# A change to a kernel

A Trainium2 kernel in Tile. Each change is traced through the code before it is run; then its result is given, and at the end why.

## The inputs

From the reference program:

~~~python
D_MODEL = 1024
BATCH = 1
SEQ = 512
DEPTH = 2
GRID_W = 64
CTX_LEN = 256
HEAD_DIM = 64
NA_HEADS = 6
NA_DIM = NA_HEADS * HEAD_DIM
NA_ROWS = 8
NA_COLS = 16
NA_QBLOCK = 16
NA_KSPAN = 32
HG_HEADS = 6
HG_DK = 64
HG_DV = 64
HG_DIM = HG_HEADS * HG_DV
HG_CHUNK = 64
CONV_DIM = 256
CONV_WIDTH = 3
MIX_DIM = NA_DIM + HG_DIM + CONV_DIM
N_EXPERTS = 16
EXPERT_DIM = 512
EC_CAPACITY_FACTOR = 2
ROPE_BASE = 10000.0
NORM_EPS = 1e-6
N_MOD = 6
N_A_LAYERS = DEPTH // 2
N_B_LAYERS = DEPTH - N_A_LAYERS
A_HEADS = D_MODEL // (2 * HEAD_DIM)
A_VDIM = 2 * HEAD_DIM
A_QK_WIDTH = A_HEADS * 2 * HEAD_DIM
A_V_WIDTH = A_HEADS * A_VDIM
B_HEADS = D_MODEL // HEAD_DIM
B_WIDTH = B_HEADS * HEAD_DIM
FFN_HIDDEN = 256 * ((8 * D_MODEL // 3 + 255) // 256)
BLOCK_Q = 128
NUM_BUCKETS = 32
MAX_DISTANCE = 128
N_MOD_2 = 9
EPS = 1e-6
_drawn_inputs = setup_inputs
def setup_inputs(seed=0):
    out = dict(first_inputs(seed))
    for name, value in second_inputs(seed + 1).items():
        if name != "x":
            out[name + "_2"] = value
    return out
def setup_inputs(seed=0):
    import zlib
    import numpy as np
    out = dict(_drawn_inputs(seed))
    spreads = {}
    factors = {'na_q_norm': 8.0,
     'na_k_norm': 8.0,
     'na_rpb': 6.395,
     'hg_norm': 3.269,
     'norm_g_2': 7.381,
     'a_lambda_2': 37.638,
     'a_subln_g_2': 25.517,
     'kv_ada_b_2': 7.976,
     'kv_norm_g_2': 8.0,
     'final_g_2': 8.079}
    for name, (base, spread) in spreads.items():
        noise = np.random.default_rng([zlib.crc32(name.encode()), seed]).standard_normal(out[name].shape)
        drawn = base * np.exp(spread * noise) if base else spread * noise
        out[name] = jnp.asarray(drawn.astype(out[name].dtype))
    for name, factor in factors.items():
        out[name] = (out[name] * factor).astype(out[name].dtype)
    return out
~~~

## The kernel

This version passes the check below. Parts that the changes do not touch are left out, as marked.

~~~python
import math
from contextlib import ExitStack, contextmanager
import numpy as np
import concourse.bass as bass
import concourse.tile as tile
from concourse import mybir
F32 = mybir.dt.float32
F32R = mybir.dt.float32r
I32 = mybir.dt.int32
BF16 = mybir.dt.bfloat16
AF = mybir.ActivationFunctionType
OP = mybir.AluOpType
AX = mybir.AxisListType
D, T, TC, KD = 1024, 512, 256, 8
TA = T + TC
CHUNKS = (8, 7, 7)
NEG = -1.0e30
KSTART = (0, 8, 24, 32)
EPS = 1e-6
LATER = 8000
def vec_layout():
    off, n = {}, 0
# ... lines 23 to 40 left out
VEC, NVEC = vec_layout()
class Slots:
    def __init__(self, pool, bufs):
        self.pool, self.bufs = pool, bufs
    def tile(self, shape, dtype, tag, name=None, bufs=None):
        return self.pool.tile(list(shape), dtype, tag=tag, name=name or tag, bufs=bufs or self.bufs[tag])
class Net:
    def __init__(self, tc, es, a, out):
        self.tc, self.nc, self.a, self.out = tc, tc.nc, a, out
        self.n = 0
        self.background, self.last, self.due = [], None, 0
        self.thread = "f", "small"
        self.cp = es.enter_context(tc.tile_pool(name="cp", bufs=1))
        self.sp = es.enter_context(tc.tile_pool(name="sp", bufs=1))
        self.rp = es.enter_context(tc.tile_pool(name="rp", bufs=2))
        self.wp = es.enter_context(tc.tile_pool(name="wp", bufs=3))
        self.gp = es.enter_context(tc.tile_pool(name="gp", bufs=2))
        self.ap = Slots(es.enter_context(tc.tile_pool(name="ap", bufs=1)), {"h": 16, "c": 24, "x": 8})
    def mark(self, label):
        pass
    @contextmanager
    def phase(self, name, sb, ps):
        with self.tc.tile_pool(name=name, bufs=1, reuse_waits="tile") as s, self.psum(name, ps):
            old, self.tp = getattr(self, "tp", None), Slots(s, sb)
            yield
            self.tp = old
    @contextmanager
    def psum(self, name, ps):
        if not ps:
            yield
            return
        with self.tc.tile_pool(name=name + "ps", bufs=1, space=bass.MemoryType.PSUM, reuse_waits="tile") as p:
            old, self.pp = getattr(self, "pp", None), Slots(p, ps)
            yield
            self.pp = old
    def later(self, by=LATER):
        return self.tc.high_priority(offset=-by)
    def bank(self, tag=None):
        return self.pp.tile([128, 512], F32, tag or self.thread[0])
    @contextmanager
    def on(self, psum, small):
        old, self.thread = self.thread, (psum, small)
        yield
        self.thread = old
    def tmp(self, tag, n=T, dtype=F32, name=None):
        return (self.tp if tag in self.tp.bufs else self.ap).tile([128, n], dtype, tag, name)
    def raw(self, src):
        t = self.rp.tile([128, 2048], F32, tag="raw", name="raw")
        n = src.shape[-1]
        self.nc.sync.dma_start(t[:, :n], src)
        return t[:, :n]
    def const(self, name, shape, src=None):
        t = self.cp.tile(list(shape), F32, name=name)
        if src is not None:
            self.nc.sync.dma_start(t, src)
        return t
    def small(self, w=8):
        tag = self.thread[1]
        return self.sp.tile([128, 16], F32, tag=tag, name=tag, bufs={"small": 20, "hsmall": 10}[tag])[:, :w]
    def vec(self, name, i=0, w=1):
        o, _ = VEC[name]
        return self.vecs[:, o + i:o + i + w]
    def consts(self):
        nc, a = self.nc, self.a
        self.vecs = self.const("vecs", (128, NVEC), a["vecs"])
        self.ident = self.const("ident", (128, 128), a["ident"])
        self.halves = self.const("halves", (128, 2), a["halves"])
        self.ones = self.cp.tile([128, 1], F32, name="ones")
        nc.vector.memset(self.ones, 1.0)
        self.junk = self.cp.tile([128, 512], BF16, name="junk")
        self.mods = {}
    def cond(self, name):
        cb = self.gp.tile([128, D], F32, tag="cb", name="cb", bufs=2)
        src = self.a[name]
        def load():
            self.paced(self.nc.gpsimd.dma_start(cb, bass.AP(tensor=src.tensor, offset=src.offset, ap=[[0, 128], [1, D]])), True)
            self.nc.scalar.activation(cb, cb, AF.Silu)
            yield
        return cb, load()
    def gemv(self, wT, tiles, targets):
        nc = self.nc
        before = None
        for t in list(tiles) + [None]:
            if t is not None:
                g = self.gp.tile([128, D], F32, tag="g", name="g")
                self.paced(nc.gpsimd.dma_start(g, wT[t]), t - tiles[0] < 2)
            if before is not None:
                for cb, dst, bias in targets:
                    at = dst[:, before[1]:before[1] + 1]
                    w = self.junk.shape[-1]
                    part = self.sp.tile([128, 2], F32, tag="part", name="part", bufs=4)
# ... lines 132 to 143 left out
    def paced(self, ins, wait=False):
        if self.last is not None:
            self.tc.add_manual_dep(ins.ins, self.last.ins.name, mybir.DependencyInfo(
                mybir.DependencyClass.Sync if wait else mybir.DependencyClass.NoSync, mybir.DependencyReason.DATA), reason="paced")
    def fill(self, n):
        self.due += n
        while self.due >= 1 and self.background:
            try:
                next(self.background[0])
                self.due -= 1
            except StopIteration:
                self.background.pop(0)
        self.due %= 1
    def drain(self, *jobs):
        while any(j in self.background for j in jobs):
            self.fill(1)
    def first_mods(self):
# ... lines 161 to 166 left out
        for k in range(KD):
            w = self.tmp("slab", 2 * D)
            nc.sync.dma_start(w, self.a["mod0"][k])
            for j in range(4):
# ... lines 171 to 181 left out
    def split(self, src, nk):
        hi, lo = [], []
        for k0 in range(0, nk, 4):
            n = min(4, nk - k0)
            wh = self.wp.tile([128, 4, 128], F32R, tag="wh", name="wh")
            wl = self.wp.tile([128, 4, 128], F32R, tag="wl", name="wl")
            self.split_act(src[:, k0:k0 + n], wh[:, :n], wl[:, :n])
            hi += [wh[:, k] for k in range(n)]
            lo += [wl[:, k] for k in range(n)]
        return hi, lo
    def split_act(self, src, hi, lo):
        self.nc.scalar.activation(hi, src, AF.Copy)
        self.nc.vector.tensor_tensor(lo, src, hi.bitcast(F32), op=OP.subtract)
    def mm3(self, out, w, h, ks, first=True, last=True):
        nc = self.nc
        (wh, wl), (hh, hl) = w, h
        ks = list(ks)
        for k in ks:
            nc.tensor.matmul(out, wh[k], hh[k], start=(first and k == ks[0]), stop=False)
            nc.tensor.matmul(out, wh[k], hl[k], start=False, stop=False)
            self.last = nc.tensor.matmul(out, wl[k], hh[k], start=False, stop=(last and k == ks[-1]))
# ... lines 203 to 215 left out
    def newton(self, y, v):
        nc = self.nc
        w = v.shape[-1]
        nc.vector.tensor_scalar(y.bitcast(I32), v.bitcast(I32), -0.5, 1597463007.0, op0=OP.mult, op1=OP.add)
        t = self.small(w)
        for _ in range(3):
            nc.vector.tensor_mul(t, y, y)
            nc.vector.scalar_tensor_tensor(t, t, -0.5, v, op0=OP.mult, op1=OP.mult)
            nc.vector.scalar_tensor_tensor(y, t, 1.5, y, op0=OP.add, op1=OP.mult)
# ... lines 225 to 238 left out
    def spread(self, y, paced=False):
        nt = y.shape[-1]
        r = self.bank()[:, :nt * 128]
        for i in range(nt):
            t = self.nc.tensor.transpose(r[:, i * 128:(i + 1) * 128], y[:, i:i + 1].to_broadcast([128, 128]), self.ident)
            if paced:
                self.paced(t)
        return r
    def stats(self, x):
        st = {}
        for k in range(KD):
            self.sq_add(st, x[k], k)
        return st
    def normed(self, x, r, A, B, split=True, pool=None, tag=None):
# ... lines 253 to 256 left out
        for k in range(KD):
            if split:
                d = self.tmp("t", n)
                nc.vector.scalar_tensor_tensor(d, x[k], A[:, k:k + 1], r, op0=OP.mult, op1=OP.mult)
                hi, lo = pool.tile([128, n], F32R, tag), pool.tile([128, n], F32R, tag)
# ... lines 262 to 264 left out
            else:
                hi = pool.tile([128, n], F32, tag)
# ... lines 267 to 270 left out
    def mod_scale(self, w, sc):
        t = self.cp.tile([128, KD], F32, name=f"ms{self.n}")
        self.n += 1
        self.nc.vector.scalar_tensor_tensor(t, sc, 1.0, w, op0=OP.add, op1=OP.mult)
        return t
    def residual(self, x, k, p, gate, st):
        self.nc.vector.scalar_tensor_tensor(x[k], p, gate[:, k:k + 1], x[k], op0=OP.mult, op1=OP.add)
        if st is not None:
            self.sq_add(st, x[k], k)
    def transposed(self, dst, src, n, tag=None):
        nc = self.nc
        p = self.bank(tag)
        for j in range(n):
            nc.tensor.transpose(p[:, j * 128:(j + 1) * 128], src[:, j * 128:(j + 1) * 128], self.ident)
        nc.scalar.activation(dst, p[:, :n * 128].rearrange("p (j m) -> p j m", m=128), AF.Copy)
    def split_mix(self, mix):
        hh, hl = [None] * KD, [None] * KD
        for k in range(KD):
            hh[k], hl[k] = self.ap.tile([128, T], F32R, "h"), self.ap.tile([128, T], F32R, "h")
            self.split_act(mix[k], hh[k], hl[k])
        return hh, hl
    def project(self, w, nf, h, evac, ks=range(KD)):
        for f2 in range(nf // 2):
            r = self.raw(w[f2]).rearrange("p (e k m) -> p e k m", e=2, k=8)
            for e in range(2):
                ws = self.split(r[:, e], 8)
                b = self.bank("m")
                self.mm3(b, ws, h, ks)
                evac(2 * f2 + e, b)
                self.fill(self.rate)
                yield
    def mixer_consts(self):
        a = self.a
        for n, shape in (("rot", (128, 128)), ("cos", (128, T)), ("sin", (128, T)), ("namask", (128, 3, 32)),
                         ("finemask", (128, 6, 32))):
            t = self.tp.pool.tile(list(shape), F32, name=n)
            self.nc.sync.dma_start(t, a[n])
            setattr(self, n, t)
    def lower_bounds(self):
        nc = self.nc
        self.lb = {}
        for dr in range(2):
# ... lines 313 to 315 left out
            t = self.cp.tile([128, 16], F32, name=f"lb{dr}")
# ... lines 317 to 326 left out
    def mixers(self, l, h, hc):
# ... lines 328 to 334 left out
        def take(n):
            self.mark(f"w_in{l}")
            with self.later():
                for _ in range(n):
                    next(cols)
        for p in range(3):
            take(5)
            self.mark(f"hgrn{l}{p}")
            with self.on("s", "hsmall"):
                self.hgrn(l, p, hg[p], mix, mixc, need)
            take(3)
# ... lines 346 to 350 left out
    def mix_in(self, l, h, hc, na, hg, cv, mix, mixc, need):
        nc = self.nc
        w = self.a[f"w_in{l}"]
        for f2 in range(15):
            raw = self.raw(w[f2]).rearrange("p (e k m) -> p e k m", e=2, k=8)
            for e in range(2):
                n, p = ORDER[2 * f2 + e]
                ctx = need or n in ("nk", "nv", "hf", "hb", "hi")
                with self.later(-LATER - 400 if l + f2 + e == 0 else -1000):
                    ws = self.split(raw[:, e], 8)
                b, bc = self.bank("m"), self.bank("m")[:, :TC] if ctx else None
                for ks in (range(4), range(4, 8)):
                    for o, v in ((b, h), (bc, hc)):
                        if o is not None:
                            self.mm3(o, ws, v, ks, ks[0] == 0, ks[-1] == 7)
                if n[0] == "n":
                    for key, s in (("l", b), ("c", bc)):
# ... lines 368 to 454 left out
    def na_bias_load(self, l, p):
        nb = self.tp.tile([128, 2, 265], F32, "nb")
        w = self.a[f"rpb{l}"]
        for r in range(8):
            self.nc.sync.dma_start(
                nb[16 * r:16 * r + 16],
                bass.AP(tensor=w.tensor, offset=w.offset + 2 * p * 520 + r * 31, ap=[[1, 16], [520, 2], [1, 265]]))
        return nb
    def na_bias(self, nb, e, v):
        s = nb[:, e, 8 * v:8 * v + 249]
        view = bass.AP(tensor=s.tensor, offset=s.offset + 7 * 31 + 31, ap=[s.ap[0], [-31, 8], [-1, 32]])
        t = self.tp.tile([128, 8, 32], F32, "bias")
        self.nc.vector.tensor_tensor(t, view, self.namask[:, v].unsqueeze(1).to_broadcast([128, 8, 32]), op=OP.add)
        return t
    def na_attention(self, l, p, d, mix, mixc, need):
# ... lines 470 to 474 left out
        m = mix[p] = self.ap.tile([128, T], F32, "x", "mix")
        mv = m.rearrange("p (r j c) -> p j r c", r=8, j=4)
        def scores(j):
            v = (0, 1, 1, 2)[j]
            S = []
# ... lines 480 to 520 left out
    def ctx_attention(self, p, d, mixc):
        nc = self.nc
        P = {}
        m = mixc[p] = self.ap.tile([128, TC], F32, "c", "mixc")
        def scores(i):
            qs = slice(128 * i, 128 * i + 128)
            for e in range(2):
                es = slice(64 * e, 64 * e + 64)
                b = self.bank()[:, :TC]
                nc.tensor.matmul(b, d["nq", "o"][es, qs], d["nk", "o"][es], start=True, stop=True)
                t, sm = self.tmp("ne", TC), self.small(4)
                nc.vector.tensor_reduce(sm[:, 0:1], b, axis=AX.X, op=OP.max, negate=True)
                nc.scalar.activation(t, b, AF.Exp, bias=sm[:, 0:1], accum_out=sm[:, 1:2])
                nc.vector.reciprocal(sm[:, 2:3], sm[:, 1:2])
                nc.vector.tensor_scalar(t, t, sm[:, 2:3], None, op0=OP.mult)
                P[i, e] = t
# ... lines 537 to 554 left out
    def conv(self, l, n, p, b, bc, d, mix, mixc):
        nc = self.nc
        o, _ = VEC[f"conv_w{l}"]
        for key, s in (("l", b), ("c", bc)):
# ... lines 559 to 564 left out
            elif n == "cu":
                z = d[key]
                nc.vector.tensor_mul(z, z, s)
                y = self.ap.tile([128, m], F32, "x" if key == "l" else "c", "mix")
# ... lines 569 to 576 left out
    def hg_gates(self, l, p, S):
# ... lines 578 to 585 left out
        if l:
            for dr in range(2):
                A, C, CA = self.lb[dr]
# ... lines 589 to 591 left out
            for dr in range(2):
                A, C, CA = self.lb[dr]
# ... lines 594 to 603 left out
        if l:
            for dr in range(2):
                C = self.lb[dr][1][:, p:p + 1]
                nc.scalar.activation(ls[:, dr], z[:, dr], AF.Exp, bias=C)
            C = [self.lb[dr][1][:, p:p + 1] for dr in range(2)]
# ... lines 609 to 616 left out
    def hgrn(self, l, p, d, mix, mixc, need):
# ... lines 618 to 620 left out
        m = mix[3 + p] = self.ap.tile([128, T], F32, "x", "mix")
        o = [None, m[:, :256], m[:, 256:]]
        segs, gs = [m], [d["hg"][:, TC:]]
        if need:
            o[0] = mixc[3 + p] = self.ap.tile([128, TC], F32, "c", "mixc")
            segs, gs = [m, o[0]], [d["hg"][:, TC:], d["hg"][:, :TC]]
        dk = self.small(12).rearrange("p (s c) -> p s c", s=2)
        nc.scalar.activation(dk, tot, AF.Exp)
        vt = self.tmp("hvt", TA).rearrange("p (c m) -> p c m", c=6)
        self.transposed(vt[:, :2], d["hi"][:, :TC], 2)
        self.transposed(vt[:, 2:], d["hi"][:, TC:], 4)
        kv = kv.rearrange("p (s c m) -> p s c m", s=2, c=6)
        for g in range(3):
            self.hg_sums(g, S, tot, vt, kv)
        orders = ((0, 1, 2, 3, 4, 5), (1, 0, 5, 4, 3, 2))
        for dr in range(2):
            od = orders[dr]
            for i in range(1, 5):
                nc.vector.scalar_tensor_tensor(kv[:, dr, od[i]], kv[:, dr, od[i - 1]], dk[:, dr, od[i]:od[i] + 1],
                                               kv[:, dr, od[i]], op0=OP.mult, op1=OP.add)
        for g in range(0 if need else 1, 3):
            sl = slice(256 * g, 256 * g + 256)
            qt = self.tmp("t1").rearrange("p (s t) -> p s t", s=2)
            nc.scalar.activation(qt[:, 0], S[:, 1, sl], AF.Exp)
            self.hg_rest(qt[:, 1], tot[:, 1], S[:, 2], g)
            nc.vector.tensor_tensor(qt, qt, q[:, sl].unsqueeze(1).to_broadcast([128, 2, 256]), op=OP.mult)
            sc = self.hg_scores(g, q, S, ks)
            po = self.bank()[:, :256]
            for e in range(2):
                es = slice(64 * e, 64 * e + 64)
                first = True
                for i in range(2):
                    c, cs = 2 * g + i, slice(128 * i, 128 * i + 128)
                    ops = [(vt[:, c, es], sc[:, e, i])]
                    for dr in range(2):
                        if c != orders[dr][0]:
                            before = orders[dr][orders[dr].index(c) - 1]
                            ops.append((kv[es, dr, before], qt[es, dr, cs]))
                    for lhsT, rhs in ops:
                        nc.tensor.matmul(po[es, cs], lhsT, rhs, start=first, stop=False, skip_group_check=True)
                        first = False
            nc.scalar.activation(o[g], po, AF.Copy)
        for s, g, rb in zip(segs, gs, self.head_rstd(segs, 64, "hx")):
            nc.vector.scalar_tensor_tensor(s, s, self.vec(f"hg_norm{l}"), rb, op0=OP.mult, op1=OP.mult)
            nc.vector.tensor_mul(s, s, g)
    def hg_rest(self, dst, tot, c, g):
        for i in range(2):
            n = 2 * g + i
            self.nc.scalar.activation(dst[:, 128 * i:128 * i + 128], c[:, 128 * n:128 * n + 128], AF.Exp, scale=-1.0,
                                      bias=tot[:, n:n + 1])
    def hg_sums(self, g, S, tot, vt, kv):
        nc = self.nc
        sl = slice(256 * g, 256 * g + 256)
        pk = self.bank()
        ke = self.tmp("t1").rearrange("p (s t) -> p s t", s=2)
        self.hg_rest(ke[:, 0], tot[:, 0], S[:, 0], g)
        nc.scalar.activation(ke[:, 1], S[:, 3, sl], AF.Exp)
        for dr in range(2):
            for i in range(2):
                nc.tensor.transpose(pk[:, (2 * dr + i) * 128:(2 * dr + i + 1) * 128], ke[:, dr, i * 128:(i + 1) * 128],
                                    self.ident)
        kt = self.tmp("kt").rearrange("p (c m) -> p c m", c=4)
        nc.scalar.activation(kt, pk.rearrange("p (c m) -> p c m", c=4), AF.Copy)
        pv = self.bank()
        for dr in range(2):
            for i in range(2):
                for e in range(2):
                    es = slice(64 * e, 64 * e + 64)
                    nc.tensor.matmul(pv[es, (2 * dr + i) * 64:(2 * dr + i + 1) * 64], kt[:, 2 * dr + i, es],
                                     vt[:, 2 * g + i, es], start=True, stop=True)
        nc.vector.tensor_copy(kv[:, :, 2 * g:2 * g + 2], pv[:, :256].rearrange("p (s c m) -> p s c m", s=2, c=2))
    def hg_scores(self, g, q, S, ks):
        nc = self.nc
        R = [self.bank()[:, :256].rearrange("p (i m) -> p i m", i=2) for _ in range(2)]
        fine = [self.bank()[:, :384].rearrange("p (i l t) -> p i l t", i=2, t=32) for _ in range(2)]
        g0 = 256 * g
        pairs = [(i, e, slice(64 * e, 64 * e + 64)) for i in range(2) for e in range(2)]
        for lv, b in enumerate((64, 32, 16, 8, 4, 2, 1)):
            x = self.tmp("hx").rearrange("p (s t) -> p s t", s=2)
            at = lambda t, off, step, last=1: bass.AP(tensor=t.tensor, offset=t.offset + off,
                                                      ap=[t.ap[0], [step, 2], [2 * b, 128 // b], [last, b]])
            r = TA + g0 + b
            nc.vector.tensor_tensor(at(x, b, 256), at(S, 3 * TA + g0 + b, -2 * TA), at(S, r + TA, -TA - 1, 0),
                                    op=OP.subtract)
            nc.vector.tensor_tensor(at(x, 0, 256), at(S, r - 1, TA + 1, 0), at(S, g0, 2 * TA), op=OP.subtract)
            nc.scalar.activation(x, x, AF.Exp)
            nc.vector.tensor_mul(x[:, 1], x[:, 1], q[:, g0:g0 + 256])
            for i, e, es in pairs:
                for u in range(0, 128, max(32, min(128, 2 * b))):
                    n = max(32, min(128, 2 * b))
                    us, ws = slice(u, u + n), slice(128 * i + u, 128 * i + u + n)
                    out = R[e][us, i, us] if b >= 32 else fine[e][us, i, lv - 2]
                    nc.tensor.matmul(out, x[es, 0, ws], x[es, 1, ws], start=True, stop=True)
        for i, e, es in pairs:
            for u in range(0, 128, 32):
                ws = slice(g0 + 128 * i + u, g0 + 128 * i + u + 32)
                nc.tensor.matmul(fine[e][u:u + 32, i, 5], ks[es, ws], q[es, ws], start=True, stop=True)
        t = self.tmp("sc").rearrange("p (e i m) -> p e i m", i=2, e=2)
        dg = self.tmp("dg", 128).rearrange("p (e i m) -> p e i m", i=2, e=2)
        for e in range(2):
            nc.scalar.activation(t[:, e], R[e], AF.Copy)
            f = self.tmp("kt", 384).rearrange("p (i l t) -> p i l t", i=2, t=32)
            nc.vector.tensor_tensor(f, fine[e], self.finemask.unsqueeze(1).to_broadcast([128, 2, 6, 32]), op=OP.mult)
            nc.vector.tensor_reduce(dg[:, e], f.rearrange("p i l t -> p i t l"), axis=AX.X, op=OP.add)
        for u in range(0, 128, 32):
            us = slice(u, u + 32)
            nc.vector.tensor_copy(t[us, :, :, us], dg[us])
        return t
    def mix_out(self, l, mix, mixc):
        nc, a = self.nc, self.a
        h = self.split_mix(mix)
        ws = [self.slab(a[f"w_out{l}"][f2]).rearrange("p (e k m) -> p e k m", e=2, k=8) for f2 in range(4)]
        x = self.load_x(a["scratch_x"] if l else a["xT"], T, (0, 1, 2, 3, 4, 6, 7, 5), nc.scalar)
        r = self.route_start(l, x, "lat", 64, a["scratch_h"], "f")
        for f in range(8):
            b = self.bank("m")
            self.mm3(b, self.split(ws[f // 2][:, f % 2], 8), h, (0, 1, 2, 3, 4, 6, 7, 5))
            self.residual(x, f, b, self.mods["lat", l][:, 16:24], r["st"])
            self.route_part(r, f)
        self.route(r)
        if l:
            return x, None, [r]
        cx = self.load_x(a["ctxT"], TC)
        rc = self.route_start(l, cx, "ctx", 32, a["scratch_c"], "r")
        for f in range(8):
            b = self.bank("m")[:, :TC]
            for k in range(8):
                nc.tensor.matmul(b, ws[f // 2][:, f % 2, k], mixc[k], start=(k == 0), stop=(k == 7))
            self.residual(cx, f, b, self.mods["ctx", l][:, 16:24], rc["st"])
            self.route_part(rc, f)
        self.route(rc)
        return x, cx, [r, rc]
    def load_x(self, src, n, ks=range(KD), queue=None):
        out = [None] * KD
        for k in ks:
            out[k] = self.ap.tile([128, n], F32, "x" if n == T else "c")
            (queue or self.nc.sync).dma_start(out[k], src[k])
        return out
    def moe_consts(self):
        a = self.a
        def const(name, shape):
            t = self.tp.pool.tile(list(shape), F32, name=name)
            self.nc.sync.dma_start(t, a[name])
            return t
        self.iota = const("iota", (128, T))
        self.tokens = const("tokens", (128, 4))
        self.slots = {c: const(f"slots{c}", (128, 128)) for c in (64, 32)}
        self.own = {c: const(f"own{c}", (128, 128 // c)) for c in (64, 32)}
    def slab(self, src):
        self.nslab += 1
        if self.nslab % 2:
            return self.raw(src)
        t = self.tmp("raw2", 2048)
        self.nc.sync.dma_start(t, src)
        return t
    def route_start(self, l, x, name, cap, scratch, tag):
        nc = self.nc
        n = x[0].shape[-1]
        m = self.mods[name, l]
        local = lambda nm, shape, dt=F32: self.tp.pool.tile(list(shape), dt, name=f"{nm}{n}")
        A, B = self.mod_scale(self.vec(f"norm2_w{l}", 0, 8), m[:, 32:40]), m[:, 24:32]
        wr, wa = local("wr", (128, 8, 16)), local("wa", (128, 8, 16))
        nc.sync.dma_start(wr, self.a[f"router{l}"])
        nc.vector.tensor_tensor(wa, wr, A.unsqueeze(2).to_broadcast([128, 8, 16]), op=OP.mult)
        p = self.bank(tag)
        for k in range(KD):
            nc.tensor.matmul(p[:, 64:80], B[:, k:k + 1].to_broadcast([128, 128]), wr[:, k],
                             start=(k == 0), stop=False, skip_group_check=True)
        return dict(x=x, gate=m[:, 40:48], cap=cap, scr=scratch, tag=tag, A=A, B=B, wa=wa, p=p, local=local, st={}, out={})
    def route_part(self, r, k):
        nc, x = self.nc, r["x"][k]
        nt = x.shape[-1] // 128
        for i in range(nt):
            nc.tensor.matmul(r["p"][:, i * 16:(i + 1) * 16], x[:, i * 128:(i + 1) * 128], r["wa"][:, k],
                             start=False, stop=(k == KD - 1 and i == nt - 1), skip_group_check=True)
        t = self.tmp("xg", 128 * nt).rearrange("p (i m) -> p i m", m=128)
        self.transposed(t, x, nt, tag=r["tag"])
        nc.sync.dma_start(r["scr"].rearrange("(i p) (k m) -> k p i m", p=128, m=128)[k], t)
    def route(self, r):
        nc = self.nc
        n, cap, p, tag, local = r["x"][0].shape[-1], r["cap"], r["p"], r["tag"], r["local"]
        nt, ne = n // 128, 128 // cap
        y = self.inv_rms(r["st"], tag)
        aux = local("aux", (128, nt, 18))
        nc.vector.tensor_copy(aux[:, :, 0], self.tokens[:, :nt])
        nc.vector.tensor_copy(aux[:, :, 1], y)
        aff = aux[:, :, 2:]
        bw = self.small(16)
        nc.vector.tensor_copy(bw, p[:, 64:80])
        for i in range(nt):
            nc.vector.scalar_tensor_tensor(aff[:, i], p[:, i * 16:(i + 1) * 16], y[:, i:i + 1], bw, op0=OP.mult, op1=OP.add)
        mx, sm = self.small(nt), self.small(nt)
        bc = lambda t: t.unsqueeze(2).to_broadcast([128, nt, 16])
        nc.vector.tensor_reduce(mx, aff, axis=AX.X, op=OP.max)
        nc.vector.tensor_tensor(aff, aff, bc(mx), op=OP.subtract)
        nc.scalar.activation(aff, aff, AF.Exp)
        nc.vector.tensor_reduce(sm, aff, axis=AX.X, op=OP.add)
        nc.vector.reciprocal(mx, sm)
        nc.vector.tensor_tensor(aff, aff, bc(mx), op=OP.mult)
        pt = self.bank(tag)[:16, :n]
        for i in range(nt):
            nc.tensor.transpose(pt[:, i * 128:(i + 1) * 128], aff[:, i], self.ident)
        wk, cum, one = (self.tmp("t" if n == T else "c", n)[:16] for _ in range(3))
        nc.vector.tensor_copy(wk, pt)
        nc.vector.memset(one, 1.0)
        m8 = self.small(8)[:16]
        for _ in range(cap // 8):
            nc.vector.max(m8, wk)
            nc.vector.match_replace(wk, m8, wk, -1.0)
        nc.vector.tensor_scalar(wk, wk, 0.0, None, op0=OP.is_lt)
        nc.vector.tensor_tensor_scan(cum, one, wk, 0.0, OP.mult, OP.add)
        nc.vector.tensor_mul(cum, cum, wk)
        ps = self.bank(tag)
        for i in range(nt):
            nc.tensor.transpose(ps[:, i * 16:(i + 1) * 16], cum[:, i * 128:(i + 1) * 128], self.ident[:16, :16])
        slot = local("slot", (128, nt, 16))
        nc.vector.tensor_copy(slot, ps[:, :16 * nt].rearrange("p (i e) -> p i e", e=16))
        ng = 16 // ne
        idx, got, val = local("idx", (128, ng), I32), local("got", (128, ng, 2)), local("val", (128, ng))
        one = self.slots[cap].rearrange("p (e c) -> p e c", e=ne)
        own = self.own[cap]
        for g in range(ng):
# ... lines 843 to 855 left out
    def gather(self, r, qd):
        cap = r["cap"]
        ng = cap // 32
        units = []
        for g in range(ng):
            gg = qd * ng + g
            t = self.tmp("row", D)
            self.nc.gpsimd.indirect_dma_start(out=t, out_offset=None, in_=r["scr"],
                                              in_offset=bass.IndirectOffsetOnAxis(ap=r["idx"][:, gg:gg + 1], axis=0))
            units.append(dict(r=r, cap=cap, row=t, e0=g * (128 // cap), idf=r["got"][:, gg, 0:1],
                              rstd=r["got"][:, gg, 1:2], val=r["val"][:, gg:gg + 1]))
        return units
    def moe(self, l, sets):
        nc, a = self.nc, self.a
        def turn(units):
            for u in units:
                u["xg"] = []
                A, B = u["r"]["A"], u["r"]["B"]
# ... lines 874 to 890 left out
        def weights(src, pieces=False):
            if not pieces:
                t = self.slab(src)
                return [t[:, e * 512:(e + 1) * 512] for e in range(4)]
            out = []
            for e in range(4):
                out.append(self.ap.tile([128, 512], F32, "h"))
                nc.sync.dma_start(out[e], src[:, e * 512:(e + 1) * 512])
            return out
        def combine(units, last):
            for r in sets:
                n = r["x"][0].shape[-1]
                mine = [u for u in units if u["r"] is r]
                for d in range(KD):
                    b = self.bank()[:, :n]
                    ops = [(u["o"][d // 4][q][:, (d % 4) * 128:(d % 4 + 1) * 128], u["oh"]) for u in mine for q in range(2)]
                    for i, (lhsT, rhs) in enumerate(ops):
                        nc.tensor.matmul(b, lhsT, rhs, start=(i == 0), stop=(i == len(ops) - 1))
                    self.residual(r["x"], d, b, r["gate"], r["out"] if last else None)
# ... lines 910 to 912 left out
        before = None
        for qd in range(4):
# ... lines 915 to 934 left out
            for half in range(2):
# ... lines 936 to 940 left out
                for u, b in zip(units, acc):
                    t = self.tmp("t")
                    nc.scalar.activation(t, b, AF.Copy, scale=u["val"])
                    hi, lo = self.ap.tile([128, T], F32R, "h"), self.ap.tile([128, T], F32R, "h")
# ... lines 945 to 952 left out
    def expert_mm(self, u, out, xg, w, start, stop):
        cap = u["cap"]
        for e in range(128 // cap):
            es = slice(e * cap, (e + 1) * cap)
            self.nc.tensor.matmul(out[es], xg[:, es], w[u["e0"] + e], start=start, stop=stop)
    def ffn(self, i, h, gate, st):
        nc, x = self.nc, self.x
        w_in, w_out = self.a["ffn_in"][i], self.a["ffn_out"][i]
        f0, o0 = 0, 0
        for c, nf in enumerate(CHUNKS):
            hh, hl = [], []
            for f in range(f0, f0 + nf):
                r = self.raw(w_in[f]).rearrange("p (g k m) -> p g k m", g=2, k=8)
                p = []
                for g in range(2):
# ... lines 968 to 979 left out
            for d2 in range(4):
                n = 2 * nf * 128
                r = self.raw(w_out[o0 + d2 * n * 128:o0 + (d2 + 1) * n * 128].rearrange("(p n) -> p n", p=128))
                r = r.rearrange("p (e k m) -> p e k m", e=2, k=nf)
                for e in range(2):
# ... lines 985 to 991 left out
    def half_gate(self, l, j):
        t = self.cp.tile([128, KD], F32, name=f"gt{l}{j}")
        self.nc.vector.tensor_scalar(t, self.mods["ada", l][:, (3 * j + 2) * 8:(3 * j + 3) * 8], 0.5, None, op0=OP.mult)
        return t
    def norm2(self, l, j, r):
        m = self.mods["ada", l]
        sh, sc = m[:, 24 * j:24 * j + 8], m[:, 24 * j + 8:24 * j + 16]
        return self.normed(self.x, r, self.mod_scale(self.vec(f"norm_g{l}{j}", 0, 8), sc), sh)
    @contextmanager
    def ffn_phase(self):
        with self.phase(f"ffn{self.n}", {"t": 4, "acc": 1, "e": 18, "junk": 1}, {"m": 4, "f": 4}):
            old, self.junk = self.junk, self.tmp("junk", D, BF16)
            yield
            self.junk = old
    def block2(self, h):
        nc, x = self.nc, self.x
        self.mark("b2 00")
        with self.ffn_phase():
            st = {}
            with self.later():
                self.toeplitz_rows()
            self.ffn(0, h, self.half_gate(0, 0), st)
# ... lines 1014 to 1016 left out
        self.rate = 0
        with self.phase("diff", {"t": 3, "acc": 1, "qk": 6, "vs": 2, "bias": 2, "e": 6, "w": 2, "o": 2, "oa": 1, "lp": 1,
                                 "mix": 8},
                        {"m": 2, "f": 6}):
# ... lines 1021 to 1024 left out
        with self.tc.tile_pool(name="kvp", bufs=1) as kvp:
            kp = Slots(kvp, {"k": 8})
            with self.ffn_phase():
                self.mark("b2 02")
                st, self.rate = {}, 2
# ... lines 1030 to 1042 left out
            self.mark("forget")
            with self.phase("forget", {"t": 3, "acc": 1, "q": 8, "fk": 3, "e": 4, "w": 3, "mix": 8}, {"m": 2, "f": 6}):
                self.b2_consts()
                st = {}
                self.forgetting(h, k, v, self.mods["ada", 1][:, 40:48], st)
                h = self.norm2(1, 2, self.spread(self.inv_rms(st)))
        self.mark("b2 12")
        with self.ffn_phase():
            st = {}
            self.ffn(3, h, self.half_gate(1, 2), st)
# ... lines 1053 to 1057 left out
    def b2_consts(self):
        self.causal = self.tp.pool.tile([128, T], F32, name="causal")
        self.nc.sync.dma_start(self.causal, self.a["causal"])
# ... lines 1061 to 1073 left out
    def toeplitz(self, h):
        nc, s = self.nc, self.a["scratch_rows"]
        g = self.tmp("vs")
        nc.sync.dma_start(g, bass.AP(tensor=s.tensor, offset=s.offset + h * 640, ap=[[1, 128], [1, T]]))
        t = self.tmp("bias")
        nc.vector.tensor_add(t, g[:, ::-1], self.causal)
        return t
    def diff_consts(self):
# ... lines 1082 to 1091 left out
        nlam = self.cp.tile([128, 1], F32, name="nlam")
        li = 0.8 - 0.6 * math.exp(-0.3 * 0)
        nc.vector.tensor_scalar(nlam, lv[:, 2:3], li, None, op0=OP.subtract)
        g8 = self.cp.tile([128, 1], F32, name="g8")
        nc.vector.tensor_scalar(g8, self.vec("subln"), 1.0 - li, None, op0=OP.mult)
        return nlam, g8
    def diff_attention(self, h, gate, st):
# ... lines 1099 to 1101 left out
        def evac(f, b):
# ... lines 1103 to 1105 left out
            else:
# ... lines 1107 to 1112 left out
                for u in range(2):
                    v = self.ap.tile([128, 2, 128], F32, "c", "vt")
# ... lines 1115 to 1121 left out
        for n in range(len(units) + ahead):
            if n < len(units):
                hd, i = units[n]
                if i == 3:
                    with self.later():
                        for _ in range(3):
                            next(cols)
# ... lines 1129 to 1160 left out
    def diff_values(self, i, w, vt, o):
        nc = self.nc
        wt = self.tmp("w").rearrange("p (j m) -> p j m", j=4)
        self.transposed(wt[:, :i + 1], w, i + 1)
        b = self.bank()
        for j in range(i + 1):
            nc.tensor.matmul(b[:, :128], wt[:, j], vt[j // 2][:, j % 2], start=(j == 0), stop=(j == i))
        nc.scalar.activation(o, b[:, :128], AF.Copy)
# ... lines 1169 to 1185 left out
    def out_project(self, w, mix, gate, st):
        self.mark("o_proj")
        for _ in self.project(w, 8, self.split_mix(mix), lambda f, b: self.residual(self.x, f, b, gate, st)):
            pass
    def shared_kv(self, h, kp):
        nc, a = self.nc, self.a
        fb = self.bank()
        fw = self.raw(a["fgate"]).rearrange("p (k m) -> p k m", k=8)
        w = ([], [])
        for k0 in (0, 4):
            t = [self.wp.tile([128, 4, 128], F32R, tag=n, name=n) for n in ("wh", "wl")]
            for s, ws in zip(t, w):
                nc.vector.memset(s.bitcast(I32), 0)
                ws += [s[:, k] for k in range(4)]
            self.split_act(fw[:, k0:k0 + 4], t[0][:, :, :16], t[1][:, :, :16])
        self.mm3(fb, w, h, range(KD))
# ... lines 1202 to 1209 left out
        self.Fq = self.cp.tile([128, 4, 16], F32, name="Fq")
# ... lines 1211 to 1215 left out
        def evac(f, b):
            if f < 8:
                t = kp.tile([128, T], F32, "k")
# ... lines 1219 to 1227 left out
            for u in range(2):
                v = self.ap.tile([128, 2, 128], F32, "c", "vt")
# ... lines 1230 to 1234 left out
    def forgetting(self, h, k, v, gate, st):
        nc, a, x = self.nc, self.a, self.x
        q = []
        def evac(f, b):
            q.append(self.tmp("q"))
            nc.scalar.activation(q[f], b, AF.Copy, scale=0.125)
        cols = self.project(a["b_q"], 8, h, evac)
        mask = self.causal
        mix, fk, P, po = [], {}, {}, {}
        def scores(p, i):
            n, qs = 128 * (i + 1), slice(128 * i, 128 * (i + 1))
            banks = []
            for e in range(2):
                es = slice(64 * e, 64 * e + 64)
                b = self.bank()
                nc.tensor.matmul(b[:, :n], q[p][es, qs], k[p][es, :n], start=True, stop=True)
                banks.append(b)
            for e, b in enumerate(banks):
                hd = 2 * p + e
                t, sm = self.tmp("e"), self.small(4)
                nc.vector.scalar_tensor_tensor(t[:, :n], fk[p, e][:, :n], self.Fq[:, i, hd:hd + 1], b[:, :n],
                                               op0=OP.subtract, op1=OP.subtract, reverse1=True)
                nc.vector.tensor_tensor_reduce(t[:, :n], t[:, :n], mask[:, 384 - 128 * i:512], 1.0, -3.0e38,
                                               OP.add, OP.max, sm[:, 0:1])
                nc.vector.tensor_scalar(sm[:, 1:2], sm[:, 0:1], -1.0, None, op0=OP.mult)
                nc.scalar.activation(t[:, :n], t[:, :n], AF.Exp, bias=sm[:, 1:2], accum_out=sm[:, 2:3])
                nc.vector.reciprocal(sm[:, 3:4], sm[:, 2:3])
                nc.vector.tensor_scalar(t[:, :n], t[:, :n], sm[:, 3:4], None, op0=OP.mult)
                P[p, i, e] = t
        def values(p, i):
            if i == 3:
                po[p] = self.bank()
            qs = slice(128 * i, 128 * (i + 1))
            pt = []
            for e in range(2):
                t = self.tmp("w").rearrange("p (j m) -> p j m", j=4)
                self.transposed(t[:, :i + 1], P.pop((p, i, e)), i + 1)
                pt.append(t)
            for j in range(i + 1):
                for e in range(2):
                    es = slice(64 * e, 64 * e + 64)
                    nc.tensor.matmul(po[p][es, qs], v[p][j // 2][:, j % 2, es], pt[e][:, j],
                                     start=(i == 3 and j == 0), stop=(i == 0 and j == i), skip_group_check=True)
            if i == 0:
                mix.append(self.tmp("mix"))
                nc.scalar.activation(mix[p], po[p], AF.Copy)
        units = [(p, i) for p in range(8) for i in (3, 2, 1, 0)]
        for n in range(len(units) + 1):
            if n < len(units):
                p, i = units[n]
                if i == 3:
                    with self.later():
                        next(cols)
                    for e in range(2):
                        b = self.bank()
                        for j in range(4):
                            nc.tensor.transpose(b[:, j * 128:(j + 1) * 128],
                                                self.Fq[:, j, 2 * p + e:2 * p + e + 1].to_broadcast([128, 128]), self.ident)
                        fk[p, e] = self.tmp("fk")
                        nc.scalar.activation(fk[p, e], b, AF.Copy)
                scores(p, i)
            if n:
                values(*units[n - 1])
        self.out_project(a["b_o"], mix, gate, st)
    def norm1(self, l, n, x, r):
        m = self.mods[n, l]
        return self.normed(x, r, self.mod_scale(self.vec(f"norm1_w{l}", 0, 8), m[:, 8:16]), m[:, 0:8])
    def run(self):
        nc, a = self.nc, self.a
        for l in range(2):
            for n in ("lat", "ctx"):
                self.mods[n, l] = self.cp.tile([128, 48], F32, name=f"m{n}{l}")
        for key, n in ((("ada", 0), 72), ("kv", 16), (("ada", 1), 72)):
            self.mods[key] = self.cp.tile([128, n], F32, name="m" + "".join(map(str, key)))
        mm = self.mods
        (cb_c, load_c), (cb_ctx, load_ctx) = self.cond("c"), self.cond("c_ctx")
        to = lambda n, l: (cb_c if n == "lat" else cb_ctx, mm[n, l], self.vec(f"b_mod{l}", 0, 48))
        self.mark("start")
        with self.phase("start", {"t": 3, "acc": 1, "accc": 1, "cs": 1, "cv": 1, "row": 1, "slab": 8}, {"m": 3, "f": 5}):
            x, cx = self.load_x(a["xT"], T), self.load_x(a["ctxT"], TC)
            st, stc = self.stats(x), self.stats(cx)
            mods = self.first_mods()
            y = self.inv_rms(st)
            next(mods), next(mods)
            r = self.spread(y, True)
            next(mods)
            y = self.inv_rms(stc, paced=True)
            next(mods)
            rc = self.spread(y, True)
            for _ in mods:
                pass
            h, hc = self.norm1(0, "lat", x, r), self.norm1(0, "ctx", cx, rc)
        jobs = {"rest0": self.gemv(a["modT0"], range(16, 48), [to("lat", 0), to("ctx", 0)]),
                "first1": self.gemv(a["modT1"], range(16), [to("lat", 1), to("ctx", 1)])}
        self.background, self.rate = [load_c, load_ctx, *jobs.values()], 1.5
        for l in range(2):
            if l:
                cb_2, load_2 = self.cond("c_2")
                ada = lambda key, w, b, tiles: self.gemv(a[w], tiles, [(cb_2, mm[key], self.vec(b, 0, a[w].shape[0]))])
                self.rate = 2
                self.background = [self.gemv(a["modT1"], range(16, 48), [to("lat", 1)]), load_2,
                                   ada(("ada", 0), "adaT0", "ada_b0", range(24))]
            with self.phase(f"mix{l}", {"ev": 3, "evc": 3, "nq": 1, "nv": 2, "nvc": 1,
                                        "ne": 4, "nt": 3, "nb": 1, "bias": 2, "hz": 1, "hq": 1, "hg": 1, "hi": 1,
                                        "hvt": 1, "ls": 1, "t1": 2, "hx": 2, "sc": 1, "dg": 1,
                                        "kt": 2}, {"m": 2, "f": 2, "s": 4}):
                mix, mixc = self.mixers(l, h, hc)
                self.drain(*self.background)
            with self.phase(f"moe{l}", {"t": 5, "acc": 1, "accc": 1, "row": 3, "xg": 6, "eh": 3, "one": 3,
                                        "ohf": 3, "ohr": 2, "raw2": 3} if l == 0 else
                            {"t": 5, "acc": 1, "row": 2, "xg": 4, "eh": 2, "one": 2, "ohf": 3, "raw2": 5}, {}):
                self.moe_consts()
                self.nslab = 0
                with self.psum(f"route{l}", {"m": 2, "f": 3, "r": 3}):
                    self.mark(f"mix_out{l}")
                    x, cx, sets = self.mix_out(l, mix, mixc)
                with self.psum(f"quads{l}", {"m": 6, "f": 2}):
                    self.moe(l, sets)
                    if l == 0:
                        for k in range(KD):
                            nc.sync.dma_start(a["scratch_x"][k], x[k])
                        r, rc = (self.spread(self.inv_rms(s["out"])) for s in sets)
                        h, hc = self.norm1(1, "lat", x, r), self.norm1(1, "ctx", cx, rc)
                    else:
                        self.x = x
                        h = self.norm2(0, 0, self.spread(self.inv_rms(sets[0]["out"])))
        self.jobs = {"ada0": ada(("ada", 0), "adaT0", "ada_b0", range(24, 72)),
                     "kv": ada("kv", "kvT", "kv_ada_b", range(16)),
                     "ada1": ada(("ada", 1), "adaT1", "ada_b1", range(72))}
        self.background = list(self.jobs.values())
        self.block2(h)
ORDER = []
for _p in range(3):
    ORDER += [(n, _p) for n in ("hq", "hf", "hb", "hi", "hg", "nq", "nk", "nv")]
ORDER += [(n, _p) for _p in range(2) for n in ("cc", "cu", "cb")]
COLUMN = {"nq": 0, "nk": 3, "nv": 6, "hq": 9, "hf": 12, "hb": 15, "hi": 18, "hg": 21, "cb": 24, "cc": 26, "cu": 28}
def packed_vecs(i):
    v = np.zeros((128, NVEC), np.float32)
    def put(name, arr):
        o, w = VEC[name]
        v[:arr.shape[0], o:o + w] = arr
    cols = lambda u: u.reshape(-1, 128).T
    put("c", cols(i["c"]))
    put("c_ctx", cols(i["c_ctx"]))
    for l in range(2):
        put(f"b_mod{l}", cols(i["b_mod"][l]))
        put(f"ada_b{l}", cols(i["ada_b_2"][l]))
        put(f"norm1_w{l}", cols(i["norm1_w"][l]))
        put(f"norm2_w{l}", cols(i["norm2_w"][l]))
        for j in range(3):
            put(f"norm_g{l}{j}", cols(i["norm_g_2"][l, j]))
        for n in ("na_q_norm", "na_k_norm", "hg_norm"):
            put(f"{n}{l}", np.tile(i[n][l], 2)[:, None])
        put(f"conv_w{l}", cols(i["conv_w"][l].reshape(-1)))
    put("kv_ada_b", cols(i["kv_ada_b_2"]))
    put("kv_norm_g", cols(i["kv_norm_g_2"]))
    put("final_g", cols(i["final_g_2"]))
    put("lb", cols(i["hg_lb_logits"].reshape(-1)))
    put("subln", i["a_subln_g_2"][0][:, None])
    put("fgate_b", i["fgate_b_2"][:, None])
    return v
def tiles2(w):
    n = w.shape[1]
    return np.ascontiguousarray(
        w.reshape(8, 128, n // 256, 2, 128).transpose(2, 1, 3, 0, 4)).reshape(n // 256, 128, 2048)
def shape_consts():
    o = {}
    n = np.arange(640) - 127
    nf = np.maximum(n, 1).astype(np.float32)
    large = 16 + (np.log(nf / np.float32(16)) / math.log(128 / 16) * 16).astype(np.int32)
    bucket = np.where(n < 16, np.maximum(n, 0), np.minimum(large, 31))
    o["buckets"] = (np.arange(32)[:, None] == bucket[None]).astype(np.float32)
    o["halves"] = np.kron(np.eye(2), np.ones((64, 1))).astype(np.float32)
    rot = np.zeros((64, 64), np.float32)
    for u in range(16):
        rot[16 + u, u] = rot[48 + u, 32 + u] = -1.0
        rot[u, 16 + u] = rot[32 + u, 48 + u] = 1.0
    o["rot"] = np.kron(np.eye(2), rot).astype(np.float32)
    t = np.arange(T)
    inv = np.float32(10000.0) ** (-np.arange(16, dtype=np.float32) / np.float32(16))
    ar = (t // 64).astype(np.float32)[:, None] * inv
    ac = (t % 64).astype(np.float32)[:, None] * inv
    ang = np.concatenate([ar, ar, ac, ac], axis=1)
    for nm, f in (("cos", np.cos), ("sin", np.sin)):
        v = f(ang).astype(np.float32).T
        o[nm] = np.concatenate([v, v])
    m = np.zeros((128, 3, 32), np.float32)
    for v, j in enumerate((0, 1, 3)):
        col = 16 * j + np.arange(128) % 16
        ws = np.clip(col - 8, 0, 48)[:, None]
        key = KSTART[j] + np.arange(32)[None]
        m[:, v] = np.where((key >= ws) & (key < ws + 16), 0.0, NEG)
    o["namask"] = m
    s, q = np.arange(32)[:, None], np.arange(32)[None]
    f = np.zeros((32, 6, 32), np.float32)
    for lv, b in enumerate((16, 8, 4, 2, 1)):
        same = s // (2 * b) == q // (2 * b)
        sr, qr = (s // b) % 2 == 1, (q // b) % 2 == 1
        f[:, lv] = same & (sr != qr)
    f[:, 5] = s == q
    o["finemask"] = np.tile(f, (4, 1, 1))
    p = np.arange(128)
    o["iota"] = np.broadcast_to(np.arange(T, dtype=np.float32), (128, T)).copy()
    o["tokens"] = (p[:, None] + 128 * np.arange(4)).astype(np.float32)
    for c in (64, 32):
        o[f"slots{c}"] = np.broadcast_to((p % c + 1).astype(np.float32), (128, 128)).copy()
        o[f"own{c}"] = (p[:, None] // c == np.arange(128 // c)).astype(np.float32)
    rel = np.arange(128)[:, None] + 384 - np.arange(T)[None]
    o["causal"] = np.where(rel >= 0, 0.0, NEG).astype(np.float32)
    return o
SCRATCH = {"scratch_x": (8, 128, T), "scratch_h": (T, D), "scratch_c": (TC, D), "scratch_rows": (8, 640)}
def pack(i):
    c = np.ascontiguousarray
    o = {"vecs": packed_vecs(i), "ident": np.eye(128, dtype=np.float32)}
    for n in ("c", "c_2"):
        o[n] = c(i[n].reshape(-1))
    o["c_ctx"] = c(i["c_ctx"].reshape(-1))
    o["xT"] = c(i["x"][0].T).reshape(8, 128, T)
    o["ctxT"] = c(i["ctx"][0].T).reshape(8, 128, TC)
    order = [COLUMN[n] + p for n, p in ORDER]
    o["mod0"] = c(i["w_mod"][0][:, :2 * D]).reshape(8, 128, 2 * D)
    for l in range(2):
        o[f"modT{l}"] = c(i["w_mod"][l].T).reshape(48, 128, D)
        o[f"w_in{l}"] = tiles2(i["w_in"][l].reshape(D, 30, 128)[:, order].reshape(D, -1))
        o[f"w_out{l}"] = tiles2(i["w_out"][l])
        o[f"router{l}"] = c(i["w_router"][l].reshape(8, 128, 16).transpose(1, 0, 2))
        f = np.zeros((6, 520), np.float32)
# ... lines 1462 to 1485 left out
def kernel(**inputs):
# ... lines 1487 to 1490 left out
    a = {k[3:]: nc.dram_tensor(k, v.shape, F32, kind="ExternalInput").ap() for k, v in arrays.items()}
    a.update({k: nc.dram_tensor(k, s, F32, kind="Internal").ap() for k, s in SCRATCH.items()})
    out = nc.dram_tensor("out", (8, 128, T), F32, kind="ExternalOutput").ap()
    with tile.TileContext(nc) as tc, ExitStack() as es:
        net = Net(tc, es, a, out)
        net.consts()
# ... lines 1497 to 1500 left out
~~~

## The check

Each version is built for the chip and then run in the instruction-level simulator with its race detector on. The run must end, and the outputs must be finite and agree with the reference within bounds. A version can fail by a data race, a semaphore race, a deadlock, NaN or inf, wrong values, a read of memory that it has not written, or a refusal by the build. The simulator fills memory that was never written with NaN and refuses most reads of bytes that still belong to an earlier tile. Tile gives a tile its slot at its first write; tiles of one tag take their slots in the order in which the code first writes them, while other ready work may be reordered; a deadlock over slots is found when the kernel is built.

## Change 1, to the kernel above

~~~diff
--- before.py
+++ after.py
@@ -729,7 +729,8 @@
     def mix_out(self, l, mix, mixc):
         nc, a = self.nc, self.a
         h = self.split_mix(mix)
-        ws = [self.slab(a[f"w_out{l}"][f2]).rearrange("p (e k m) -> p e k m", e=2, k=8) for f2 in range(4)]
+        with self.later(-2000):
+            ws = [self.slab(a[f"w_out{l}"][f2]).rearrange("p (e k m) -> p e k m", e=2, k=8) for f2 in range(4)]
         x = self.load_x(a["scratch_x"] if l else a["xT"], T, (0, 1, 2, 3, 4, 6, 7, 5), nc.scalar)
         r = self.route_start(l, x, "lat", 64, a["scratch_h"], "f")
         for f in range(8):
~~~

### Trace

1. Hunk 1, in `mix_out`: the list `ws = [self.slab(...) for f2 in range(4)]` is wrapped in `with self.later(-2000):`. `later(by)` returns `high_priority(offset=-by)`, so this is offset +2000. It touches four `nc.sync.dma_start` loads of `w_out{l}[f2]` into tags `raw` (pool `rp`) and `raw2` (phase pool `moe{l}`). No shape, index, PSUM bank, operand or `bufs` changes, and the program order is the same.

2. Direction of the offset. `later()` gives offset −8000 and defers work. `mix_in` uses `later(-1000)` around `split`, giving +1000. So +2000 asks the scheduler to issue these four loads earlier.

3. Which slots? `self.nslab = 0` is set just before `mix_out`.
   - f2=0: nslab=1, odd, `raw`.
   - f2=1: nslab=2, `raw2`.
   - f2=2: nslab=3, `raw`.
   - f2=3: nslab=4, `raw2`.
   `raw` has 2 slots, and both are taken by `ws[0]` and `ws[2]`. `raw2` has 3 slots (l=0) or 5 (l=1), of which two are taken. Each tile is [128, 2048] fp32, 8192 bytes per partition. The slot counts are unchanged, so no pool grows.

4. Can `ws[0]` take a `raw` slot ahead of an earlier `raw` tile and starve it? The earlier ones are the 15 tiles of `raw = self.raw(w[f2])` in `mix_in`, numbered 0 to 14, written before `mix_out` in program order. Tiles of one tag are first written in code order, so the sequence stays 0, …, 14, `ws[0]`, `ws[2]` whatever the priority. With two slots, `ws[0]` needs tile 13 released and `ws[2]` needs tile 14 released. Those tiles are read by `self.split(raw[:, e], 8)` for e=0,1 in `mix_in`. None of those readers reads `ws`, so they and `ws` likely form no cycle over `raw`.

5. Can `ws[1]` and `ws[3]` land on bytes of phase `mix{l}` still in use? The pool `moe{l}` opens after `mix{l}` closes and may cover the same bytes. Both are made by `tile_pool(name=name, bufs=1, reuse_waits="tile")`, read by its name as a per-tile wait on the earlier occupant. A priority changes the scheduler's choice among ready instructions, while the wait comes from the dependency tracking. `ws[1]` and `ws[3]` are the first `raw2` tiles of a fresh pool, so no tile of their own tag precedes them. The earlier occupants' readers belong to `mixers` and need nothing from `mix_out`.

6. Neighbours on the sync queue. Before the loads in program order stand `moe_consts` (`iota`, `tokens`, `slots64/32`, `own64/32`) and, in the mixer phase, `mixer_consts`, `na_bias_load` and the `raw` loads. Could an early `ws` load sit at the head of the queue, waiting for a release that needs a later sync DMA? Tile gives the slot at the first write during scheduling, so the load is placed once its slot is free, after the instructions that free it are already placed. Every wait then points backward in one schedule, which gives no cycle. The loads passing `moe_consts` is harmless, since those write separate named tiles first read in `route` or later. The `x` loads go on `nc.scalar`.

7. Read after write of `ws`. Readers are `self.split(ws[f // 2][:, f % 2], 8)`: f=0,1 read `ws[0]`; f=4 reads `ws[2][:, 0]`; f=7 reads `ws[3][:, 1]`. At l=0 the context loop reads them again as `matmul(b, ws[f // 2][:, f % 2, k], mixc[k])`. Each DMA fills all 2048 columns (2×8×128). The Trainium skill, "DMA: Bandwidth & Descriptors", states that only the full completion count means the data has landed and that queue order does not order DMAs. Tile emits that wait for each reader from the tile's access history, so the new issue position carries no ordering duty.

8. Source side. `w_out{l}` is an `ExternalInput` that no printed line writes, so an earlier read races with nothing. The `scratch_x` write and reread lie outside the `with` block.

9. After the block. Does holding `raw` longer block anyone? The next `slab` calls come from `weights` in `moe` (nslab=5, `raw`), which wait for `ws[0]` to be released after f=1 of the last loop that reads it, as program order already demands. The background jobs use `gp` tags `g` and `cb`, not `raw`, and are drained before the phase. `ws` remains in scope after the `with`.

10. Parts of `mixers`, `mix_in` and `moe` are left out; the steps above rest on printed lines only.

11. No fault was found, and the arithmetic is identical. The riskiest access is the earlier write of `ws[1]` and `ws[3]` into bytes just left by `mix{l}`, closed by the wait on the earlier occupant, which comes from the dependency tracking. The next is `ws[0]` on `raw`, closed by same-tag write order. A remaining small risk is a build deadlock from a shifted schedule. The version is expected to pass.

Verdict before the run: it passes the check (chance of passing: 92 in 100).

### Result

The version passed the check.

## Why change 1 passed

A near version deadlocked:

~~~text
DeadlockException: Deadlock detected!
Tile raw_6106 (needed by I-6107, InstDMACopy from kernel.py::90) is waiting for a slot of tag 'raw' (without tag= or offset=, a tile's tag is its name) of pool 'rp' (bufs=2); all of that tag's slots are held by raw_6102, raw_6104.
Tile h_7188 (needed by I-7189, InstDMACopy from kernel.py::898) is waiting for a slot of tag 'h' (without tag= or offset=, a tile's tag is its name) of pool 'ap' (bufs=16); all of that tag's slots are held by h_6070, h_6071, h_6074, h_6075, h_6078, h_6079, h_6082, h_6083, h_6086, h_6087, h_6090, h_6091, h_6094, h_6095, h_6098, h_6099.
[cut]
~~~

From that version to this one:

~~~diff
--- before.py
+++ after.py
@@ -730,5 +730,6 @@
         nc, a = self.nc, self.a
         h = self.split_mix(mix)
-        ws = [(self.raw if f2 < 2 else self.slab)(a[f"w_out{l}"][f2]).rearrange("p (e k m) -> p e k m", e=2, k=8) for f2 in range(4)]
+        with self.later(-2000):
+            ws = [self.slab(a[f"w_out{l}"][f2]).rearrange("p (e k m) -> p e k m", e=2, k=8) for f2 in range(4)]
         x = self.load_x(a["scratch_x"] if l else a["xT"], T, (0, 1, 2, 3, 4, 6, 7, 5), nc.scalar)
         r = self.route_start(l, x, "lat", 64, a["scratch_h"], "f")
@@ -1346,5 +1347,5 @@
                 self.moe_consts()
                 self.nslab = 0
-                with self.psum(f"route{l}", {"m": 3, "f": 3, "r": 2}):
+                with self.psum(f"route{l}", {"m": 2, "f": 3, "r": 3}):
                     self.mark(f"mix_out{l}")
                     x, cx, sets = self.mix_out(l, mix, mixc)
~~~

The change only moves the priority of four `dma_start` loads. The tags they take still come from `slab`, whose `if self.nslab % 2:` alternates from `self.nslab = 0`: `ws[0]` and `ws[2]` on `raw`, `ws[1]` and `ws[3]` on `raw2`. That is the weakest place. At l=0 all four slabs stay live together, because the context loop rereads `ws[f // 2][:, f % 2, k]` after the latent loop. The deciding rule, from the code and confirmed by the message: tiles of one tag that are live together must fit its `bufs`. Two `raw` tiles fit `bufs=2`.

The near version wrote `(self.raw if f2 < 2 else self.slab)`. That puts f2=0 and f2=1 on `raw`, and f2=2 too, since `nslab` becomes 1. The message shows `raw_6106` waiting while `raw_6102` and `raw_6104` hold both slots, likely `ws[2]`, `ws[0]` and `ws[1]`. `ws[0]` is freed only after the context loop's f=1, whose `self.bank("m")` tile is first written after those of the latent loop, by same-tag write order; the latent loop cannot pass f=4 without `ws[2]`. The message is cut and does not show that closing edge; it is read from the code. The versions also differ in the PSUM counts of `route{l}` (`m` 3 against 2, `r` 2 against 3); the printed part of the message names neither tag. The `h_7188` line is likely downstream. Tile found the deadlock while building, so no program existed.

The trace in hindsight. Step 3 decided it: two `raw` tiles in two slots, two `raw2` tiles in 3 or 5, with step 7 noting the context loop's reread. Steps 4 and 6 closed the ordering risk by same-tag write order and slot allocation at first write. Step 10 is false in saying that all steps rest on printed lines only. Step 2's direction of the offset and step 5's reading of `reuse_waits="tile"` were guessed from names. Step 9's next `slab` call, nslab=5, rested on left-out lines of `moe`. The pass settles step 11's build-deadlock doubt and, in the simulator only, the reuse of `mix{l}` bytes; a chip run is not run.

To carry over. When an edit touches loads into rotating pool tags, even only their priority, count per tag the tiles that must be live together, rereads by a later loop included, against that tag's `bufs`.
